# A change to a kernel

A Trainium2 kernel in Tile. Each change is traced through the code before it is run; then its result is given, and at the end why.

## The inputs

From the reference program:

~~~python
D_MODEL = 1024
BATCH = 1
SEQ = 512
DEPTH = 2
HEAD_DIM = 64
BLOCK_Q = 128
ROPE_THETA = 10000.0
EPS = 1e-6
N_BRANCH = 3
FOX_HEADS = 8
FOX_WIDTH = FOX_HEADS * HEAD_DIM
DSA_HEADS = 8
DSA_WIDTH = DSA_HEADS * HEAD_DIM
DSA_KV_RANK = 128
IDX_HEADS = 8
IDX_DIM = 64
DSA_TOPK_MAX = 256
SB_HEADS = 8
SB_WIDTH = SB_HEADS * HEAD_DIM
IN_SIZES = (FOX_WIDTH, FOX_WIDTH, FOX_WIDTH, FOX_HEADS, FOX_WIDTH,
            DSA_WIDTH, DSA_KV_RANK, IDX_HEADS * IDX_DIM, IDX_DIM, IDX_HEADS, DSA_WIDTH,
            SB_WIDTH, SB_WIDTH, SB_WIDTH, SB_WIDTH,
            N_BRANCH * D_MODEL)
N_IN = sum(IN_SIZES)
kernel_name = "hybrid_fox_dsa_stickbreak_gated_block"
_drawn_inputs = setup_inputs
def setup_inputs(seed: int = 0) -> dict:
    key = jax.random.key(seed)
    ks = jax.random.split(key, 16)
    nrm = lambda k, shape, s: jax.random.normal(k, shape, jnp.float32) * s
    D = D_MODEL
    x = nrm(ks[0], (BATCH, SEQ, D), 1.0)
    c = nrm(ks[1], (BATCH, D), 1.0)
    offsets = jax.random.randint(ks[2], (BATCH, 1), 0, SEQ, dtype=jnp.int32)
    positions = jnp.arange(SEQ, dtype=jnp.int32)[None, :] + offsets
    return {
        "x": x,
        "c": c,
        "positions": positions,
        "w_ada": nrm(ks[3], (DEPTH, D, 3 * D), 0.5 * D ** -0.5),
        "b_ada": nrm(ks[4], (DEPTH, 3 * D), 0.02),
        "g_norm": 1.0 + nrm(ks[5], (DEPTH, D), 0.02),
        "w_in": nrm(ks[6], (DEPTH, D, N_IN), D ** -0.5),
        "b_fgt": 2.0 + nrm(ks[7], (DEPTH, FOX_HEADS), 0.5),
        "g_kv": 1.0 + nrm(ks[8], (DEPTH, DSA_KV_RANK), 0.02),
        "w_kv_up": nrm(ks[9], (DEPTH, DSA_KV_RANK, 2 * HEAD_DIM), DSA_KV_RANK ** -0.5),
        "w_br_fox": nrm(ks[10], (DEPTH, FOX_WIDTH, D), FOX_WIDTH ** -0.5),
        "w_br_dsa": nrm(ks[11], (DEPTH, DSA_WIDTH, D), DSA_WIDTH ** -0.5),
        "w_br_sb": nrm(ks[12], (DEPTH, SB_WIDTH, D), SB_WIDTH ** -0.5),
        "w_out": nrm(ks[13], (DEPTH, D, D), D ** -0.5),
        "g_final": 1.0 + nrm(ks[14], (D,), 0.02),
    }
def setup_inputs(seed=0):
    import zlib
    import numpy as np
    out = dict(_drawn_inputs(seed))
    spreads = {}
    factors = {'b_ada': 4.034, 'g_norm': 8.0, 'b_fgt': 2.985, 'g_kv': 8.0, 'g_final': 2.876}
    for name, (base, spread) in spreads.items():
        noise = np.random.default_rng([zlib.crc32(name.encode()), seed]).standard_normal(out[name].shape)
        drawn = base * np.exp(spread * noise) if base else spread * noise
        out[name] = __import__('jax').numpy.asarray(drawn.astype(out[name].dtype))
    for name, factor in factors.items():
        out[name] = (out[name] * factor).astype(out[name].dtype)
    return out
~~~

## The kernel

This version passes the check below. Parts that the changes do not touch are left out, as marked.

~~~python
from contextlib import ExitStack
from collections import deque
from itertools import chain
import numpy as np
import concourse.bass as bass
import concourse.tile as tile
from concourse import mybir
from concourse.masks import make_identity
from concourse._compat import with_exitstack
F32 = mybir.dt.float32
F32R = mybir.dt.float32r
I32 = mybir.dt.int32
AF = mybir.ActivationFunctionType
ALU = mybir.AluOpType
P = 128
D = 1024
S = 512
KC = D // P
NB = S // P
NH = 8
HD = 64
DEPTH = 2
EPS = 1e-6
BIG = 1.0e30
SENT = -2.0e38
NEG = -3.0e38
O_FQ, O_FK, O_FV, O_FF, O_FG = 0, 512, 1024, 1536, 1544
O_DQ, O_DCKV, O_DIQ, O_DIK, O_DG = 2056, 2568, 2696, 3208, 3280
O_SQ, O_SK, O_SV, O_SG, O_MERGE = 3792, 4304, 4816, 5328, 5840
NSM = 208
class Trunk:
    def __init__(self, ctx, tc, args):
        self.tc = tc
        self.nc = tc.nc
        self.a = args
        self.sb = ctx.enter_context(tc.tile_pool(name="sb", bufs=1))
        self.pp = ctx.enter_context(tc.tile_pool(name="pp", bufs=1, space=bass.MemoryType.PSUM))
        self.dr = ctx.enter_context(tc.tile_pool(name="dr", bufs=1, space=bass.MemoryType.DRAM))
        self.n = 0
        self.now = 0.0
        self.threads = []
        self.ready = {}
    def t(self, shape, dt, tag, bufs=1):
        self.n += 1
        return self.sb.tile(shape, dt, tag=tag, name=f"{tag}_{self.n}", bufs=bufs)
    def ps(self, tag, shape=(P, 512)):
        self.n += 1
        bufs = {"g": 3, "s": 2, "t": 2, "a": 1}[tag]
        return self.pp.tile(list(shape), F32, tag="p" + tag, name=f"p{tag}_{self.n}", bufs=bufs)
    def mm(self, o, s, m, first, last):
        self.now += int(np.prod(m.shape[1:])) / 2400.0
        self.nc.tensor.matmul(o, s, m, start=first, stop=last, skip_group_check=True)
    def tp(self, o, i, n=P):
        self.now += 0.109
        self.nc.tensor.transpose(o, i, self.ident[:n, :n])
    def mark(self, key, us=0.0):
        self.ready[key] = self.now + us
    def has(self, *key):
        return lambda: self.ready.get(key, 1e9) <= self.now
    def spawn(self, gen, us=0.0):
        self.threads.append([self.now + us, gen])
    def poll(self):
        for th in list(self.threads):
            w = th[0]
            if w() if callable(w) else w <= self.now:
                r = next(th[1], None)
                if r is None:
                    self.threads.remove(th)
                else:
                    th[0] = r if callable(r) else self.now + r
    def go(self, stream):
        wait, more, idle = None, True, 0
        while more or self.threads:
            t = self.now
            self.poll()
            if wait is None or wait():
                wait = next(stream, False)
                more = wait is not False
                wait = wait or (None if more else (lambda: False))
            if self.now == t:
                self.now += 0.1
                idle += 1
                assert idle < 5000, list(self.ready)
            else:
                idle = 0
    def hi(self, out, in_, scale=1.0):
        self.nc.scalar.activation(out, in_, AF.Copy, scale=scale)
    def lo(self, out, in_, hi, scale=None):
        if scale is None:
            self.nc.vector.tensor_tensor(out, in_, hi.bitcast(F32), ALU.subtract)
        else:
            self.nc.vector.scalar_tensor_tensor(out, in_, scale, hi.bitcast(F32), ALU.mult, ALU.subtract)
    def load(self, src, kc):
        raw = self.t([P, 1024], F32, "raw", 2)
        n = src.shape[1]
        v = raw[:, : kc * n].rearrange("p (k n) -> p k n", k=kc)
        self.nc.sync.dma_start(v, src.rearrange("(k p) n -> p k n", p=P))
        return v
    def split(self, v):
        _, a, b = v.shape
        wh = self.t([P, 1024], F32R, "wh", 4)[:, : a * b].rearrange("p (k n) -> p k n", k=a)
        wl = self.t([P, 1024], F32R, "wl", 4)[:, : a * b].rearrange("p (k n) -> p k n", k=a)
        self.hi(wh, v)
        self.lo(wl, v, wh)
        return wh, wl
    def mm3(self, ps, sh, sl, mh, ml, first, last):
        self.mm(ps, sh, mh, first, False)
        self.mm(ps, sh, ml, False, False)
        self.mm(ps, sl, mh, False, last)
    def gemm_a(self, ps, w, x, ks=range(KC), ts=slice(0, S)):
        wh, wl = w
        xh, xl = x
        for k in ks:
            self.mm3(ps[:, ts], wh[:, k, :], wl[:, k, :], xh[:, k, ts], xl[:, k, ts], k == 0, k == KC - 1)
            yield
    def gemm_b(self, ps, ws, n, tbs, ks=range(KC)):
        for i, tb in enumerate(tbs):
            sl = slice(tb * P, tb * P + P)
            o = ps[:, i * n:(i + 1) * n]
            for k in ks:
                wh, wl = ws[k // 4]
                hh, hl = self.hH[:, k, sl], self.hL[:, k, sl]
                self.mm(o, hh, wh[:, k % 4, :], k == 0 and i == 0, False)
                self.mm(o, hh, wl[:, k % 4, :], False, False)
                self.mm(o, hl, wh[:, k % 4, :], False, k == KC - 1)
                yield
    def win(self, l, col, n):
        return self.a["w_in"][l, :, col:col + n]
    def a_unit(self, l, col):
        return self.split(self.load(self.win(l, col, P), KC))
    def b_unit(self, l, col):
        return [self.split(self.load(self.a["w_in"][l, j * 512:(j + 1) * 512, col:col + 256], 4)) for j in range(2)]
    def a_gemm(self, l, col, post):
        w = self.a_unit(l, col)
        ps = self.ps("g")
        yield from self.gemm_a(ps, w, (self.hH, self.hL))
        post(ps)
    def b_gemm(self, l, col, tbs, post):
        ws = self.b_unit(l, col)
        for i in range(0, len(tbs), 2):
            ps = self.ps("g")
            yield from self.gemm_b(ps, ws, 256, tbs[i:i + 2])
            post(i // 2, ps)
    def setup(self):
        nc, a = self.nc, self.a
        self.ident = self.t([P, P], F32, "ident")
        make_identity(nc, self.ident)
        self.ones = self.t([P, 1], F32, "ones")
        nc.gpsimd.memset(self.ones, 1.0)
        self.mhalf = self.t([P, 4], F32, "mhalf")
        nc.gpsimd.memset(self.mhalf, -0.5)
        self.pen0 = self.t([P, P], F32, "pen0")
        nc.gpsimd.memset(self.pen0, 0.0)
        nc.gpsimd.affine_select(self.pen0, self.pen0, [[-1, P]], ALU.is_ge, BIG, base=0, channel_multiplier=1)
        prm = self.t([P, P], F32, "tmp", 2)
        row = lambda ap: ap.rearrange("(k p) -> k p", p=P)
        nc.sync.dma_start(prm[0:8, :], row(a["c"][0]))
        nc.sync.dma_start(prm[8:24, :], a["g_norm"].rearrange("l (k p) -> (l k) p", p=P))
        nc.sync.dma_start(prm[24:72, :], a["b_ada"].rearrange("l (k p) -> (l k) p", p=P))
        nc.sync.dma_start(prm[72:80, :], row(a["g_final"]))
        pt = self.ps("t")
        self.tp(pt[:, :80], prm[:80, :], 80)
        self.prm = self.t([P, 80], F32, "prm")
        nc.vector.tensor_copy(self.prm, pt[:, :80])
        th = self.t([P, 8], F32, "th")
        nc.scalar.activation(th, self.prm[:, 0:8], AF.Tanh, scale=0.5)
        self.sc = self.t([P, 8], F32, "sc")
        nc.vector.scalar_tensor_tensor(self.sc, th, 1.0, self.prm[:, 0:8], ALU.add, ALU.mult)
        nc.vector.tensor_scalar(self.sc, self.sc, 0.5, None, ALU.mult)
        self.bf = []
        for l in range(DEPTH):
            b = self.t([NH, 1], F32, f"bf{l}")
            nc.scalar.dma_start(b, a["b_fgt"][l, :].unsqueeze(1))
            self.bf.append(b)
    def rope_tables(self):
# ... lines 176 to 196 left out
        for quarter, dst, neg in ((0.25, self.C, 0), (0.0, self.Sg, 1)):
# ... lines 198 to 207 left out
            nc.vector.tensor_scalar(dst[:, :, :half], dst[:, :, half:], -1.0 if neg else 1.0, None, ALU.mult)
    def ada_sum(self, l, part, b, w, acc, v, j, k):
        nc = self.nc
        if k == 0:
            nc.vector.tensor_scalar(acc, v[:, j, :], self.sc[:, 0:1], None, ALU.mult)
        else:
            nc.vector.scalar_tensor_tensor(acc, v[:, j, :], self.sc[:, k:k + 1], acc, ALU.mult, ALU.add)
    def ada_end(self, l, part, b, w, acc, m, tag):
        nc = self.nc
        n = w // P
        pt = self.ps(tag)
        for j in range(n):
            self.mm(pt[:, j:j + 1], acc[:, j * P:(j + 1) * P], self.ones, True, True)
        c = slice(b * n, b * n + n)
        base = 24 + 24 * l + 8 * part + n * b
        nc.vector.tensor_tensor(m[:, c], pt[:, 0:n], self.prm[:, base:base + n], ALU.add)
        if part == 1:
            g = 8 + 8 * l + n * b
            nc.vector.scalar_tensor_tensor(m[:, c], m[:, c], 1.0, self.prm[:, g:g + n], ALU.add, ALU.mult)
        if part == 2:
            nc.vector.tensor_scalar(m[:, c], m[:, c], 0.25, None, ALU.mult)
    def ada(self, l, part, out, gap):
        out[part] = m = self.t([P, 8], F32, f"mod{part}", 2)
        for b in range(4):
            acc = self.t([P, 256], F32, "ada")
            for q in range(2):
                src = self.a["w_ada"][l, q * 512:(q + 1) * 512, part * D + b * 256:part * D + b * 256 + 256]
                v = self.load(src, 4)
                for j in range(4):
                    self.ada_sum(l, part, b, 256, acc, v, j, 4 * q + j)
                yield gap
            self.ada_end(l, part, b, 256, acc, m, "t")
        self.mark(("ada", l, part), 2.0)
    def ada_first(self, b):
        accs = [self.t([P, 512], F32, "fm", 2) for _ in range(2)]
        for k in range(KC):
            for part in (1, 0):
                v = self.t([P, 1, 512], F32, "y", 8)
                col = part * D + b * 512
                self.nc.sync.dma_start(v[:, 0, :], self.a["w_ada"][0, k * P:(k + 1) * P, col:col + 512])
                self.ada_sum(0, part, b, 512, accs[part], v, 0, k)
        return accs
    def rstd(self, out, ssq, n):
        nc = self.nc
        nc.vector.tensor_scalar(out, ssq, 1.0 / n, EPS, ALU.mult, ALU.add)
        nc.gpsimd.tensor_tensor(out, out, self.mhalf[:, :out.shape[1]], ALU.pow)
    def load_x(self):
        xt = []
        for j in range(2):
            v = self.t([P, 2, D], F32, "vs", 2)
            self.nc.sync.dma_start(v, self.a["x"][0, j * 256:(j + 1) * 256, :].rearrange("(t p) d -> p t d", p=P))
            xt.append(v)
        return xt
# ... lines 261 to 264 left out
        for tb in range(NB):
# ... lines 266 to 277 left out
    def rows(self, r, tag, tbs):
        rb = self.ps(tag)
        for i, tb in enumerate(tbs):
            self.tp(rb[:, i * P:(i + 1) * P], r[:, tb:tb + 1].to_broadcast([P, P]))
        return rb
    def new_h(self):
        self.hH = self.t([P, KC, S], F32R, "hH")
        self.hL = self.t([P, KC, S], F32R, "hL")
    def make_h(self, xc, rb, gs, shift, ks, ts):
        nc = self.nc
        n = ts.stop - ts.start
        for k in ks:
            t = self.t([P, S], F32, "tm", 2)[:, :n]
            nc.vector.scalar_tensor_tensor(t, xc[k][:, ts], gs[:, k:k + 1], rb[:, :n], ALU.mult, ALU.mult)
            nc.scalar.activation(self.hH[:, k, ts], t, AF.Identity, bias=shift[:, k:k + 1])
            nc.vector.scalar_tensor_tensor(self.hL[:, k, ts], t, shift[:, k:k + 1], self.hH[:, k, ts].bitcast(F32),
                                           ALU.add, ALU.subtract)
    def rope(self, outs, x, cb, sb):
        nc = self.nc
        _, n, _ = x.shape
        sw = lambda v: v.rearrange("p n (t f) -> p n t f", t=2)
        t1 = self.t([P, n, HD], F32, "rt1")
        t2 = self.t([P, n, HD], F32, "rt2")
        nc.vector.tensor_tensor(t1, x, cb, ALU.mult)
        nc.vector.tensor_tensor(sw(t2), sw(x)[:, :, ::-1, :], sw(sb), ALU.mult)
        for o in outs:
            nc.vector.tensor_tensor(o, t1, t2, ALU.add)
    def stack_q(self, q, ps, odd, scale):
        a = slice(64, 128) if odd else slice(0, 64)
        b = slice(0, 64) if odd else slice(64, 128)
        self.hi(q[a, :], ps[a, :], scale)
        self.lo(q[b, :], ps[a, :], q[a, :], scale)
    def stack_k(self, src, tags=(("kh", 5), ("kl", 3))):
        pt = self.ps("t")
        for tb in range(NB):
            self.tp(pt[:, tb * P:(tb + 1) * P], src[:, tb, :])
        kh, kl = [self.t([P, S], F32R, *x) for x in tags]
        self.hi(kh, pt)
        self.lo(kl, pt, kh)
        return kh, kl
    def small_load(self, l, j):
        raw = self.t([P, 4, NSM], F32, "raw", 2)
        for dst, col, n in ((0, O_DCKV, 128), (128, O_DIK, 72), (200, O_FF, 8)):
            self.nc.sync.dma_start(raw[:, :, dst:dst + n],
                                   self.a["w_in"][l, j * 512:(j + 1) * 512, col:col + n].rearrange("(k p) n -> p k n", p=P))
        return self.split(raw)
    def small_take(self, sms, ps):
        sms.append(self.t([P, 2, NSM], F32, "tm", 2))
        self.nc.scalar.copy(sms[-1], ps[:, :2 * NSM].rearrange("p (t n) -> p t n", t=2))
    def small_post(self, l, sms):
# ... lines 328 to 338 left out
        for tb in range(NB):
# ... lines 340 to 342 left out
        self.rstd(r, ssq, P)
        kn = self.t([P, NB, P], F32, "tmp", 2)
        for tb in range(NB):
            nc.vector.scalar_tensor_tensor(kn[:, tb, :], sm[tb][:, 0:P], r[:, tb:tb + 1], gkv, ALU.mult, ALU.mult)
        ik = self.t([P, NB, P], F32, "tmp", 2)
        for u in range(2):
            v = ik[:, 2 * u:2 * u + 2, :]
            self.rope([v[:, :, 0:64], v[:, :, 64:128]], sms[u][:, :, 128:192],
                      self.C[:, 2 * u:2 * u + 2, :], self.Sg[:, 2 * u:2 * u + 2, :])
        iw = self.t([P, NB, NH], F32, "iw")
        for u in range(2):
            nc.vector.tensor_scalar(iw[:, 2 * u:2 * u + 2, :], sms[u][:, :, 192:200], float(NH ** -0.5), float(HD ** -0.5),
                                    ALU.mult, ALU.mult)
        self.iw = iw
        pt = self.ps("t")
        for tb in range(NB):
            self.tp(pt[:NH, tb * P:(tb + 1) * P], sm[tb][:, 200:208])
        z = self.t([NH, S], F32, "fm", 2)
        w = self.t([NH, S], F32, "fm", 2)
        nc.scalar.activation(z, pt[:NH, :], AF.Identity, bias=self.bf[l])
        nc.scalar.activation(w, z, AF.Abs)
        nc.scalar.activation(w, w, AF.Sigmoid)
        nc.scalar.activation(w, w, AF.Ln)
        nc.vector.scalar_tensor_tensor(z, z, 0.0, w, ALU.min, ALU.add)
        nc.vector.tensor_tensor_scan(w, z, z, 0.0, ALU.add, ALU.bypass)
        self.frow = []
        for j in range(2):
            fr = self.t([P, S], F32, "mix", 8)
            nc.scalar.dma_start(fr[0:P:32, :], w[4 * j:4 * j + 4, :])
            self.frow.append(fr)
        yield 8.0
        pt = self.ps("t")
        for tb in range(NB):
            self.tp(pt[:, tb * P:(tb + 1) * P], kn[:, tb, :])
        nh = self.t([P, S], F32R, "y", 8)
        nl = self.t([P, S], F32R, "y", 8)
        self.hi(nh, pt)
        self.lo(nl, pt, nh)
        yield 3.0
        self.ik = self.stack_k(ik, (("y", 8), ("y", 8)))
        self.mark(("ik", l), 3.0)
        ps = self.ps("a")
        for tb in range(NB):
            s = slice(tb * P, tb * P + P)
            for i, (x, y) in enumerate(((nh, wh), (nh, wl), (nl, wh))):
                self.mm(ps[:, s], x[:, s], y, i == 0, i == 2)
        kv = ps.rearrange("p (t c) -> p t c", t=NB)
        dv = self.t([P, NB, 192], F32R, "dvs")
        self.hi(dv[:, :, 0:64], kv[:, :, 64:128])
        self.hi(dv[:, :, 128:192], kv[:, :, 64:128])
        self.lo(dv[:, :, 64:128], kv[:, :, 64:128], dv[:, :, 0:64])
        self.dv = dv
        dk = self.t([P, NB, P], F32, "tmp", 2)
        self.rope([dk[:, :, 0:64], dk[:, :, 64:128]], kv[:, :, 0:64], self.C, self.Sg)
        yield 5.0
        self.dk = self.stack_k(dk)
    def rope_bank(self, ps, tbs, qs, off, scale, key):
        rs = []
        for i, tb in enumerate(tbs):
            r = self.t([P, 4, HD], F32, "rq", 3)
            sh = [P, 4, HD]
            self.rope([r], ps[:, i * 256:(i + 1) * 256].rearrange("p (h d) -> p h d", h=4),
                      self.C[:, tb:tb + 1, :].to_broadcast(sh), self.Sg[:, tb:tb + 1, :].to_broadcast(sh))
            rs.append(r)
        yield 3.0
        n = len(tbs) * P
        pt = self.ps("t")
        for i, r in enumerate(rs):
            for j in range(2):
                self.tp(pt[:, j * n + i * P:j * n + (i + 1) * P], r[:, 2 * j:2 * j + 2, :].rearrange("p h d -> p (h d)"))
        if not qs:
            qs += [self.t([P, S], F32R, "qst", 6) for _ in range(4)]
        for h in range(4):
            j = h // 2
            self.stack_q(qs[h][:, off:off + n], pt[:, j * n:(j + 1) * n], h % 2, scale)
        if key:
            self.mark(key, 3.0)
    def rope_q(self, l, col, tbs, scale, qs, key):
        def post(i, ps):
            last = 2 * i + 2 >= len(tbs)
            self.spawn(self.rope_bank(ps, tbs[2 * i:2 * i + 2], qs, 2 * i * P, scale, key if last else None))
        yield from self.b_gemm(l, col, tbs, post)
    def indexer(self, l, iqs):
        nc = self.nc
        self.score = [None] + [self.t([P, (b + 1) * P], F32, f"score{b}") for b in range(1, NB)]
        yield self.has("ik", l)
        kh, kl = self.ik
        for h in range(NH):
            if h % 4 == 0:
                yield self.has("iq", l, h // 4)
            q = iqs[h // 4][h % 4]
            for b in range(1, NB):
                n = (b + 1) * P
                ps = self.ps("s")
                st = q[:, (b - 1) * P:b * P]
                self.mm(ps[:, :n], st, kh[:, :n], True, False)
                self.mm(ps[:, :n], st, kl[:, :n], False, True)
                r = self.t([P, 512], F32, "tmp", 2)
                nc.scalar.activation(r[:, :n], ps[:, :n], AF.Relu)
                s = self.score[b]
                w = self.iw[:, b, h:h + 1]
                if h == 0:
                    nc.vector.tensor_scalar(s, r[:, :n], w, None, ALU.mult)
                else:
                    nc.vector.scalar_tensor_tensor(s, r[:, :n], w, s, ALU.mult, ALU.add)
                yield IDX_GAP
            self.mark(("ix", l, h))
        for b in range(1, NB):
            d = self.score[b][:, b * P:(b + 1) * P]
            nc.gpsimd.affine_select(d, d, [[-1, P]], ALU.is_ge, NEG, base=0, channel_multiplier=1)
        yield from self.topk()
    def topk(self):
        nc = self.nc
        for b in range(1, NB):
            s = self.score[b]
            for _ in range(16):
                m8 = self.t([P, 8], F32, "m8", 2)
                nc.vector.max(m8, s)
                nc.vector.match_replace(s, m8, s, SENT)
                yield TOPK_GAP
            nc.vector.tensor_scalar(s, s, SENT, BIG, ALU.not_equal, ALU.mult)
    def softmax_block(self, ps, bias, n, b, den):
        nc = self.nc
        p = self.t([P, n], F32, f"pr{b}", 1 + (b != 1))
        nm = self.t([P, 1], F32, "nm", 4)
        nc.vector.tensor_tensor_reduce(p, ps[:, :n], bias, 1.0, 3.0e38, ALU.add, ALU.min, nm)
        nc.scalar.activation(p, p, AF.Exp, bias=nm, scale=-1.0, accum_out=den)
        return p
    def fox_block(self, h, b, q, kh, kl, hr, den):
        nc = self.nc
        n = (b + 1) * P
        part = 32 * (h % 4)
        fm = self.t([P, 512], F32, "fm", 2)
        nc.gpsimd.partition_broadcast(fm[:, :n], self.frow[h // 4][part:part + 1, :n])
        d = fm[:, b * P:n]
        nc.gpsimd.affine_select(d, d, [[-1, P]], ALU.is_ge, BIG, base=0, channel_multiplier=1)
        ps = self.ps("s")
# ... lines 480 to 482 left out
        return self.softmax_block(ps, fm[:, :n], n, b, den[:, b:b + 1])
    def dsa_block(self, b, q, den):
        kh, kl = self.dk
        n = (b + 1) * P
        ps = self.ps("s")
        st = q[:, b * P:n]
        self.mm(ps[:, :n], st, kh[:, :n], True, False)
        self.mm(ps[:, :n], st, kl[:, :n], False, True)
        pen = self.pen0 if b == 0 else self.score[b]
        return self.softmax_block(ps, pen, n, b, den[:, b:b + 1])
    def sb_block(self, b, q, kh, kl, hr):
# ... lines 494 to 496 left out
        ps = self.ps("s")
# ... lines 498 to 500 left out
        s = self.t([P, n], F32, f"pr{b}", 1 + (b != 1))
        nc.scalar.activation(u[:, :n], ps[:, :n], AF.Sigmoid, scale=-1.0)
        nc.scalar.activation(s, ps[:, :n], AF.Sigmoid)
        nc.gpsimd.affine_select(u[:, c], u[:, c], [[-1, P]], ALU.is_ge, 1.0, base=-1, channel_multiplier=1)
        nc.gpsimd.affine_select(s[:, c], s[:, c], [[-1, P]], ALU.is_ge, 0.0, base=-1, channel_multiplier=1)
        rev = u[:, :n][:, ::-1]
        nc.vector.tensor_tensor_scan(rev, rev, rev, 1.0, ALU.mult, ALU.bypass)
        nc.vector.tensor_tensor(s[:, :n - 1], s[:, :n - 1], u[:, 1:n], ALU.mult)
        return s
    def head(self, l, kind, h, y, den, block, vst, done):
        pr = []
        for b in range(NB):
            pr.append(block(b))
            yield QK_GAP
        self.mark(("qk", l, kind, h))
        yield SM_GAP
        yield lambda: not self.av_busy
        self.av_busy = True
        av = self.ps("a")
        th, tl = {}, {}
        for kb in range(NB + 1):
            if kb < NB:
                n = (NB - kb) * P
                pt = self.ps("t")
                for qb in range(kb, NB):
                    self.tp(pt[:, (qb - kb) * P:(qb - kb + 1) * P], pr[qb][:, kb * P:(kb + 1) * P])
                th[kb] = self.t([P, 512], F32R, "pt", 4)
                tl[kb] = self.t([P, 512], F32R, "pt", 4)
                self.hi(th[kb][:, :n], pt[:, :n])
                self.lo(tl[kb][:, :n], pt[:, :n], th[kb][:, :n])
            if kb:
                k = kb - 1
                n = (NB - k) * P
                self.mm(av[:, k * P:], vst(k), th[k][:, :n], k == 0, False)
                self.mm(av[:, k * P:], vst(k), tl[k][:, :n], False, k == NB - 1)
            if kb < NB:
                yield AV_GAP
        self.av_busy = False
        self.take_av(y, h % 2, av)
        if h % 2:
            self.spawn(done())
    def gate_tile(self, ps):
        nc = self.nc
        th = self.t([P, S], F32, "tmp", 2)
        nc.scalar.activation(th, ps, AF.Tanh, scale=0.5)
        g = self.t([P, S], F32, "gt", 2)
        nc.vector.scalar_tensor_tensor(g, th, 1.0, ps, ALU.add, ALU.mult)
        return g
    def take_av(self, y, o, av):
        nc = self.nc
        a = slice(64 * o, 64 * o + 64)
        b = slice(64 - 64 * o, 128 - 64 * o)
        nc.scalar.copy(y[a, :], av[b, :])
        nc.vector.tensor_tensor(y[a, :], y[a, :], av[a, :], ALU.add)
    def finish_pair(self, l, kind, p, gs, y, den, ys, wait):
        nc = self.nc
        g = gs[p]
        if den is not None:
            nc.vector.reciprocal(den, den)
            dx = self.t([P, NB, 2, HD], F32, "tmp", 2)
            nc.gpsimd.tensor_copy(dx, den.rearrange("p j b -> p b j").unsqueeze(3).to_broadcast([P, NB, 2, HD]))
            yield 5.0
            rp = self.ps("t")
            for b in range(NB):
                self.tp(rp[:, b * P:(b + 1) * P], dx[:, b, :, :].rearrange("p j d -> p (j d)"))
            nc.vector.tensor_tensor(g, g, rp, ALU.mult)
        nc.vector.tensor_tensor(y, y, g, ALU.mult)
        if wait:
            yield wait
        yh = self.t([P, S], F32R, "y", 8)
        yl = self.t([P, S], F32R, "y", 8)
        self.hi(yh, y)
        self.lo(yl, y, yh)
        ys[p] = (yh, yl)
        self.mark((kind, l, "y", p), 4.0)
    def values(self, l, col, u, out, key):
        nc = self.nc
        out[u] = vs = self.t([P, NB, 4 * P], F32R, "vs", 2)
        def post(i, ps):
            pv = ps.rearrange("p (a b d) -> p a b d", a=4, b=2)
            dst = vs[:, 2 * i:2 * i + 2, :].rearrange("p t (a b d) -> p (t a) b d", a=2, b=4)
            self.hi(dst[:, :, 0::3, :], pv)
            self.lo(dst[:, :, 1:3, :], pv, dst[:, :, 0::3, :])
            if i:
                self.mark(key, 3.0)
        yield from self.b_gemm(l, col + u * 256, range(NB), post)
    def pair_q(self, ps, scale, q):
        for o in range(2):
            q.append(self.t([P, S], F32R, "qst", 6))
            self.stack_q(q[-1], ps, o, scale)
    def pair_k(self, ps, k):
        kl = self.t([P, S], F32R, "kl", 3)
        for o in range(2):
            a = slice(64 * o, 64 * o + 64)
            b = slice(64 - 64 * o, 128 - 64 * o)
            kh = self.t([P, S], F32R, "kh", 5)
            self.hi(kh[a, :], ps[a, :])
            self.hi(kh[b, :], ps[a, :])
            self.lo(kl[a, :], ps[a, :], kh[a, :])
            k.append(kh)
        k.append(kl)
    def pair(self, l, kind, cols, p, scale, st):
        q, k = st[p] = ([], [])
        yield from self.a_gemm(l, cols[0] + p * P, lambda ps: self.pair_q(ps, scale, q))
        yield from self.a_gemm(l, cols[1] + p * P, lambda ps: self.pair_k(ps, k))
        self.mark((kind, l, "pair", p), 3.0)
    def silu(self, l, col, p, gs):
        def post(ps):
            gs[p] = self.gate_tile(ps)
        yield from self.a_gemm(l, col + p * P, post)
    def gate(self, l, b, m, th):
        yield from self.a_gemm(l, O_MERGE + b * D + m * P,
                               lambda ps: self.nc.scalar.activation(th, ps, AF.Tanh, scale=0.5))
    def merge(self, l, b, m, wname, ys, th, wb):
        nc = self.nc
        if m % 2 == 0:
            wb[:] = self.split(self.load(self.a[wname][l, :, m * P:m * P + 256], 4))
        py = self.ps("g")
        wh, wl = wb
        c = slice((m % 2) * P, (m % 2) * P + P)
        for k in range(4):
            self.mm3(py, wh[:, k, c], wl[:, k, c], ys[k][0], ys[k][1], k == 0, k == 3)
            yield
        nc.vector.scalar_tensor_tensor(th, th, 1.0, py, ALU.add, ALU.mult)
        if b:
            e = nc.gpsimd if b == 2 else nc.vector
            e.tensor_tensor(self.mix[m], self.mix[m], th, ALU.add)
    def project(self, l, gate, out, st):
        nc = self.nc
        last = l + 1 == DEPTH
        mH = self.t([P, KC, S], F32R, "hH")
        mL = self.t([P, KC, S], F32R, "hL")
        for m in range(KC):
            self.hi(mH[:, m, :], self.mix[m])
            self.lo(mL[:, m, :], self.mix[m], mH[:, m, :])
        xc = st["xc"] = []
        acc = self.t([P, S], F32, "fm", 2)
        r = st["r"] = self.t([P, NB], F32, "rstd", 2)
        rows = [self.t([P, 2, D], F32, "vs", 2) for _ in range(2)] if last else None
        wu, pss, xrs = {}, {}, {}
        nh = 4
        def rest(m, ts):
            ps, xn = pss[m][:, ts], xc[m][:, ts]
            nc.vector.scalar_tensor_tensor(xn, ps, gate[:, m:m + 1], xrs[m][:, ts], ALU.mult, ALU.add)
# ... lines 645 to 661 left out
            if m == KC - 1:
# ... lines 663 to 682 left out
                self.mark(("h", l + 1, u), 0.0)
        for half in (None, 0, 1):
            for m in (range(KC - nh) if half is None else range(KC - nh, KC)):
                ts = slice(0, S) if half is None else slice(half * 256, half * 256 + 256)
                if not half:
                    wu[m] = self.split(self.load(self.a["w_out"][l, :, m * P:(m + 1) * P], KC))
                    xrs[m] = self.t([P, S], F32, "yf", 4)
                    nc.scalar.dma_start(xrs[m], self.xd[m])
                    xc.append(self.t([P, S], F32, "mix", 8))
                    pss[m] = self.ps("s" if m > 4 and m % 2 else "g")
                yield from self.gemm_a(pss[m], wu[m], (mH, mL), range(KC), ts)
                self.spawn(rest(m, ts))
    def opening(self, l, fox, st, gs, xc, mod):
        q, k = st[0] = ([], [])
        sms = []
        h = (self.hH, self.hL) if l else None
        sps = [self.ps("s") for _ in range(2)]
        if l == 0:
            self.new_h()
            h = (self.hH, self.hL)
            accs = self.ada_first(0)
            for part in (1, 0):
                self.ada_end(0, part, 0, 512, accs[part], mod[part], "a")
            whole = slice(0, S)
            rb = self.rows(st["r"], "t", range(NB))
            self.make_h(xc, rb, mod[1], mod[0], range(4), whole)
            ws = [self.small_load(0, 0)]
            wu = [self.a_unit(0, c) for c in fox]
            pss = [self.ps("g") for _ in wu]
            accs = self.ada_first(1)
            for part in range(2):
                if part:
                    for p in (1, 0):
                        self.ada_end(0, p, 1, 512, accs[p], mod[p], "a")
                    self.make_h(xc, rb, mod[1], mod[0], range(4, 8), whole)
                    ws.append(self.small_load(0, 1))
                    for j in range(KC):
                        self.tc.keep_in_program_order(self.nc.sync.dma_start(self.xd[j], xc[j]))
                ks = range(4 * part, 4 * part + 4)
                for u in range(2):
                    yield from self.gemm_b(sps[u], ws, NSM, (2 * u, 2 * u + 1), ks)
                    if part:
                        self.small_take(sms, sps[u])
                if part:
                    self.spawn(self.small_post(l, sms), 2.0)
                for w, ps in zip(wu, pss):
                    yield from self.gemm_a(ps, w, h, ks)
        else:
            ws = [self.small_load(l, j) for j in range(2)]
            wu = [self.a_unit(l, c) for c in fox[:2]]
            pss = [self.ps("g") for _ in range(2)]
            for u in range(2):
                if u:
                    yield self.has("h", l, 1)
                ts = slice(u * 256, u * 256 + 256)
                yield from self.gemm_b(sps[u], ws, NSM, (2 * u, 2 * u + 1))
                self.small_take(sms, sps[u])
                if u:
                    self.spawn(self.small_post(l, sms), 2.0)
                for w, ps in zip(wu, pss):
                    yield from self.gemm_a(ps, w, h, range(KC), ts)
            wu.append(self.a_unit(l, fox[2]))
            pss.append(self.ps("g"))
            yield from self.gemm_a(pss[2], wu[2], h)
        self.pair_q(pss[0], -0.125, q)
        self.pair_k(pss[1], k)
        gs[0] = self.gate_tile(pss[2])
        self.mark(("fox", l, "pair", 0), 3.0)
    def attention(self, l, L):
        hr = lambda o: slice(64 * o, 64 * o + 64)
        self.av_busy = False
        self.spawn(self.indexer(l, L["iq"]))
        for kind, scale, period in (("fox", -0.125, FOX_T), ("sb", 0.125, SB_T), ("dsa", -0.125, DSA_T)):
            st, gs, ys = L[kind]
            den = y = None
            for h in range(NH):
                p, o = h // 2, h % 2
                if kind == "dsa":
                    yield self.has("dq", l, h // 4)
                    q = L["dq"][h // 4][h % 4]
                    vst = lambda kb, o=o: self.dv[:, kb, 64 * o:64 * o + P]
                else:
                    yield self.has(kind, l, "pair", p)
                    yield self.has("v" + kind, l, h // 4)
                    q, k = st[p][0][o], st[p][1]
                    vst = lambda kb, h=h, vs=L["v" + kind]: vs[h // 4][:, kb, (h % 4) * P:(h % 4 + 1) * P]
                if o == 0:
                    y = self.t([P, S], F32, "yf", 4)
                    den = None if kind == "sb" else self.t([P, 2, NB], F32, "den", 2)
                if kind == "fox":
                    block = lambda b, h=h, q=q, k=k, o=o, d=den[:, o, :]: self.fox_block(h, b, q, k[o], k[2], hr(o), d)
                elif kind == "sb":
                    block = lambda b, q=q, k=k, o=o: self.sb_block(b, q, k[o], k[2], hr(o))
                else:
                    block = lambda b, q=q, d=den[:, o, :]: self.dsa_block(b, q, d)
                wait = {"fox": None, "sb": self.has("merged", l, 0), "dsa": self.has("merged", l, 2)}[kind]
                done = lambda kind=kind, p=p, gs=gs, y=y, den=den, ys=ys, wait=wait: self.finish_pair(
                    l, kind, p, gs, y, den, ys, wait)
                self.spawn(self.head(l, kind, h, y, den, block, vst, done))
                yield period
    def later(self, l, mod, nxt):
        parts = [(l, 2, mod)] + ([(l + 1, 0, nxt), (l + 1, 1, nxt)] if l + 1 < DEPTH else [])
        for ll, part, out in parts:
            yield from self.ada(ll, part, out, 400.0 / (8 * len(parts)))
    def layer(self, l, xc, mod, nxt, out, carry):
        fox, sb = (O_FQ, O_FK, O_FG), (O_SQ, O_SK, O_SG)
        L = {k: ({}, {}, {}) for k in ("fox", "sb", "dsa")}
        L.update(iq=[[], []], dq=[[], []], vfox={}, vsb={})
        F, B, A = L["fox"], L["sb"], L["dsa"]
        F[0].update(r=carry.get("r"))
        yield from self.opening(l, fox, F[0], F[1], xc, mod)
        self.spawn(self.attention(l, L))
        self.spawn(self.later(l, mod, nxt), 40.0)
        diq = lambda u: self.rope_q(l, O_DIQ + u * 256, (1, 2, 3), 1.0, L["iq"][u], ("iq", l, u))
        dq = lambda u: self.rope_q(l, O_DQ + u * 256, range(NB), -0.125, L["dq"][u], ("dq", l, u))
        val = lambda kind, col, u: self.values(l, col, u, L["v" + kind], ("v" + kind, l, u))
        pair = lambda kind, cols, p, scale: self.pair(l, kind, cols, p, scale, L[kind][0])
        silu = lambda kind, col, p: self.silu(l, col, p, L[kind][1])
        self.mix = [None] * KC
        def gate0(m):
            self.mix[m] = self.t([P, S], F32, "mix", 8)
            yield from self.gate(l, 0, m, self.mix[m])
# ... lines 805 to 834 left out
        self.mark(("merged", l, 0))
        yield self.has("qk", l, "sb", 5)
        yield from dq(0)
        yield from silu("dsa", O_DG, 0)
        ths = [None] * KC
        def gate2(m):
            ths[m] = self.t([P, S], F32, "tm", 2)
            yield from self.gate(l, 2, m, ths[m])
        v1 = [None, None]
        def gate1(m):
            if m % 4 == 0:
                v1[m // 4] = self.t([P, 4, S], F32, "vs", 2)
            yield from self.gate(l, 1, m, v1[m // 4][:, m % 4, :])
        yield from gate2(0)
        yield from gate1(0)
        for p in range(4):
            yield self.has("sb", l, "y", p)
        for m in range(KC):
            if m + 1 < KC:
                yield from gate2(m + 1)
            if m == 1:
                yield from silu("dsa", O_DG, 1)
            if m == 3:
                yield self.has("qk", l, "dsa", 1)
                yield from dq(1)
            if m == 6:
                yield from silu("dsa", O_DG, 2)
            yield from self.merge(l, 2, m, "w_br_sb", B[2], ths[m], wb)
        self.mark(("merged", l, 2))
        for m in range(1, KC):
            if m == 3:
                yield from silu("dsa", O_DG, 3)
            yield from gate1(m)
        for p in range(4):
            yield self.has("dsa", l, "y", p)
        for m in range(KC):
            yield from self.merge(l, 1, m, "w_br_dsa", A[2], v1[m // 4][:, m % 4, :], wb)
        yield self.has("ada", l, 2)
        if l + 1 < DEPTH:
            yield self.has("ada", l + 1, 0)
            yield self.has("ada", l + 1, 1)
        carry["mod"] = nxt
        yield from self.project(l, mod[2], out, carry)
        if l + 1 < DEPTH:
            yield self.has("h", l + 1, 0)
    def program(self, out):
        xt = self.load_x()
        mod = {part: self.t([P, 8], F32, f"mod{part}", 2) for part in (0, 1)}
        xc, r = self.first_x(xt)
        self.rope_tables()
        carry = {"r": r}
        for l in range(DEPTH):
            nxt = {}
            yield from self.layer(l, xc, mod, nxt, out, carry)
            xc, mod = carry["xc"], nxt
    def run(self, out):
        self.xd = self.dr.tile([KC, P, S], F32, name="xd")
        with self.tc.manual_schedule(engines={mybir.EngineType.PE}):
            self.setup()
            self.go(self.program(out))
IDX_GAP, TOPK_GAP = 1.3, 1.0
QK_GAP, SM_GAP, AV_GAP = 1.6, 2.0, 1.8
FOX_T, SB_T, DSA_T = 17.0, 15.0, 17.0
@with_exitstack
def trunk_kernel(ctx: ExitStack, tc: tile.TileContext, args, out):
    Trunk(ctx, tc, args).run(out)
_INS = ["x", "c", "positions", "w_ada", "b_ada", "g_norm", "w_in", "b_fgt", "g_kv", "w_kv_up",
        "w_br_fox", "w_br_dsa", "w_br_sb", "w_out", "g_final"]
_OUTS = [((1, S, D), "float32")]
def kernel(**inputs):
    import numpy as _np
    import concourse.bacc as _bacc
# ... lines 907 to 911 left out
    for name in _INS:
        a = _np.ascontiguousarray(inputs[name])
        if a.dtype.kind in "iu":
            a = a.astype(_np.int64)
        arrays[f"in_{name}_dram"] = a
        args[name] = nc.dram_tensor(f"in_{name}_dram", a.shape, _mybir.dt.from_np(a.dtype), kind="ExternalInput").ap()
    outs = []
    for i, (shape, dtype) in enumerate(_OUTS):
        dt = _mybir.dt.from_np(_np.dtype(dtype))
        outs.append(nc.dram_tensor(f"out_{i}_dram", shape, dt, kind="ExternalOutput").ap())
# ... lines 922 to 927 left out
~~~

## The check

Each version is built for the chip and then run in the instruction-level simulator with its race detector on. The run must end, and the outputs must be finite and agree with the reference within bounds. A version can fail by a data race, a semaphore race, a deadlock, NaN or inf, wrong values, a read of memory that it has not written, or a refusal by the build. The simulator fills memory that was never written with NaN and refuses most reads of bytes that still belong to an earlier tile. Tile gives a tile its slot at its first write; tiles of one tag take their slots in the order in which the code first writes them, while other ready work may be reordered; a deadlock over slots is found when the kernel is built. The race detector takes semaphore waits and drains, with what follows from them, as order. Queue order serves between TensorE's matmuls and transposes, except in the row-tile case below; on another engine it does not order a compute instruction's write after an earlier compute instruction's read, whatever the distance. It also counts as data races, when nothing orders them, two engines on one PSUM bank and 32-partition quadrant, reads included; two matmuls from different row tiles of one tiling mode into one bank and quadrant; and two Pool instructions in which different Q7 cores both read or both write the same 16 partitions, the cores being counted from each operand's start partition. A wait on an engine's compute instruction covers its earlier compute instructions. Most reads of SBUF or PSUM bytes last written under another tensor's name are refused, padding included.

## Change 1, to the kernel above

~~~diff
--- before.py
+++ after.py
@@ -40,6 +40,7 @@
         self.now = 0.0
         self.threads = []
         self.ready = {}
+        self.tfree = [0.0, 0.0]
     def t(self, shape, dt, tag, bufs=1):
         self.n += 1
         return self.sb.tile(shape, dt, tag=tag, name=f"{tag}_{self.n}", bufs=bufs)
@@ -68,6 +69,9 @@
                     self.threads.remove(th)
                 else:
                     th[0] = r if callable(r) else self.now + r
+    def bank(self, us):
+        yield lambda: min(self.tfree) <= self.now
+        self.tfree[self.tfree.index(min(self.tfree))] = self.now + us
     def go(self, stream):
         wait, more, idle = None, True, 0
         while more or self.threads:
@@ -236,6 +240,7 @@
                 for j in range(4):
                     self.ada_sum(l, part, b, 256, acc, v, j, 4 * q + j)
                 yield gap
+            yield from self.bank(1.0)
             self.ada_end(l, part, b, 256, acc, m, "t")
         self.mark(("ada", l, part), 2.0)
     def ada_first(self, b):
@@ -354,12 +359,20 @@
             nc.vector.tensor_scalar(iw[:, 2 * u:2 * u + 2, :], sms[u][:, :, 192:200], float(NH ** -0.5), float(HD ** -0.5),
                                     ALU.mult, ALU.mult)
         self.iw = iw
+        yield 8.0
+        pt = self.ps("t")
+        for tb in range(NB):
+            self.tp(pt[:, tb * P:(tb + 1) * P], kn[:, tb, :])
+        nh = self.t([P, S], F32R, "y", 8)
+        nl = self.t([P, S], F32R, "y", 8)
+        self.hi(nh, pt)
+        self.lo(nl, pt, nh)
         pt = self.ps("t")
         for tb in range(NB):
             self.tp(pt[:NH, tb * P:(tb + 1) * P], sm[tb][:, 200:208])
         z = self.t([NH, S], F32, "fm", 2)
         w = self.t([NH, S], F32, "fm", 2)
-        nc.scalar.activation(z, pt[:NH, :], AF.Identity, bias=self.bf[l])
+        self.tc.keep_in_program_order(nc.scalar.activation(z, pt[:NH, :], AF.Identity, bias=self.bf[l]))
         nc.scalar.activation(w, z, AF.Abs)
         nc.scalar.activation(w, w, AF.Sigmoid)
         nc.scalar.activation(w, w, AF.Ln)
@@ -370,14 +383,6 @@
             fr = self.t([P, S], F32, "mix", 8)
             nc.scalar.dma_start(fr[0:P:32, :], w[4 * j:4 * j + 4, :])
             self.frow.append(fr)
-        yield 8.0
-        pt = self.ps("t")
-        for tb in range(NB):
-            self.tp(pt[:, tb * P:(tb + 1) * P], kn[:, tb, :])
-        nh = self.t([P, S], F32R, "y", 8)
-        nl = self.t([P, S], F32R, "y", 8)
-        self.hi(nh, pt)
-        self.lo(nl, pt, nh)
         yield 3.0
         self.ik = self.stack_k(ik, (("y", 8), ("y", 8)))
         self.mark(("ik", l), 3.0)
@@ -395,6 +400,7 @@
         dk = self.t([P, NB, P], F32, "tmp", 2)
         self.rope([dk[:, :, 0:64], dk[:, :, 64:128]], kv[:, :, 0:64], self.C, self.Sg)
         yield 5.0
+        yield from self.bank(3.0)
         self.dk = self.stack_k(dk)
     def rope_bank(self, ps, tbs, qs, off, scale, key):
         rs = []
@@ -404,7 +410,8 @@
             self.rope([r], ps[:, i * 256:(i + 1) * 256].rearrange("p (h d) -> p h d", h=4),
                       self.C[:, tb:tb + 1, :].to_broadcast(sh), self.Sg[:, tb:tb + 1, :].to_broadcast(sh))
             rs.append(r)
-        yield 3.0
+        yield ROPE_GAP
+        yield from self.bank(6.5)
         n = len(tbs) * P
         pt = self.ps("t")
         for i, r in enumerate(rs):
@@ -457,7 +464,7 @@
             s = self.score[b]
             for _ in range(16):
                 m8 = self.t([P, 8], F32, "m8", 2)
-                nc.vector.max(m8, s)
+                self.tc.keep_in_program_order(nc.vector.max(m8, s))
                 nc.vector.match_replace(s, m8, s, SENT)
                 yield TOPK_GAP
             nc.vector.tensor_scalar(s, s, SENT, BIG, ALU.not_equal, ALU.mult)
@@ -507,9 +514,11 @@
         nc.vector.tensor_tensor_scan(rev, rev, rev, 1.0, ALU.mult, ALU.bypass)
         nc.vector.tensor_tensor(s[:, :n - 1], s[:, :n - 1], u[:, 1:n], ALU.mult)
         return s
-    def head(self, l, kind, h, y, den, block, vst, done):
+    def head(self, l, kind, h, prev, y, den, block, vst, done):
         pr = []
         for b in range(NB):
+            if b == 1 and prev:
+                yield self.has("t", *prev)
             pr.append(block(b))
             yield QK_GAP
         self.mark(("qk", l, kind, h))
@@ -520,6 +529,7 @@
         th, tl = {}, {}
         for kb in range(NB + 1):
             if kb < NB:
+                yield from self.bank(2.5)
                 n = (NB - kb) * P
                 pt = self.ps("t")
                 for qb in range(kb, NB):
@@ -528,6 +538,8 @@
                 tl[kb] = self.t([P, 512], F32R, "pt", 4)
                 self.hi(th[kb][:, :n], pt[:, :n])
                 self.lo(tl[kb][:, :n], pt[:, :n], th[kb][:, :n])
+                if kb == 1:
+                    self.mark(("t", l, kind, h))
             if kb:
                 k = kb - 1
                 n = (NB - k) * P
@@ -554,12 +566,14 @@
         nc.vector.tensor_tensor(y[a, :], y[a, :], av[a, :], ALU.add)
     def finish_pair(self, l, kind, p, gs, y, den, ys, wait):
         nc = self.nc
+        yield lambda: p in gs
         g = gs[p]
         if den is not None:
             nc.vector.reciprocal(den, den)
             dx = self.t([P, NB, 2, HD], F32, "tmp", 2)
-            nc.gpsimd.tensor_copy(dx, den.rearrange("p j b -> p b j").unsqueeze(3).to_broadcast([P, NB, 2, HD]))
+            nc.scalar.copy(dx, den.rearrange("p j b -> p b j").unsqueeze(3).to_broadcast([P, NB, 2, HD]))
             yield 5.0
+            yield from self.bank(2.0)
             rp = self.ps("t")
             for b in range(NB):
                 self.tp(rp[:, b * P:(b + 1) * P], dx[:, b, :, :].rearrange("p j d -> p (j d)"))
@@ -623,8 +637,7 @@
             yield
         nc.vector.scalar_tensor_tensor(th, th, 1.0, py, ALU.add, ALU.mult)
         if b:
-            e = nc.gpsimd if b == 2 else nc.vector
-            e.tensor_tensor(self.mix[m], self.mix[m], th, ALU.add)
+            nc.vector.tensor_tensor(self.mix[m], self.mix[m], th, ALU.add)
     def project(self, l, gate, out, st):
         nc = self.nc
         last = l + 1 == DEPTH
@@ -695,6 +708,9 @@
     def opening(self, l, fox, st, gs, xc, mod):
         q, k = st[0] = ([], [])
         sms = []
+        def take_gate(ps):
+            gs[0] = self.gate_tile(ps)
+        post = (lambda ps: self.pair_q(ps, -0.125, q), lambda ps: self.pair_k(ps, k), take_gate)
         h = (self.hH, self.hL) if l else None
         sps = [self.ps("s") for _ in range(2)]
         if l == 0:
@@ -719,14 +735,16 @@
                     for j in range(KC):
                         self.tc.keep_in_program_order(self.nc.sync.dma_start(self.xd[j], xc[j]))
                 ks = range(4 * part, 4 * part + 4)
-                for u in range(2):
-                    yield from self.gemm_b(sps[u], ws, NSM, (2 * u, 2 * u + 1), ks)
-                    if part:
-                        self.small_take(sms, sps[u])
-                if part:
-                    self.spawn(self.small_post(l, sms), 2.0)
-                for w, ps in zip(wu, pss):
-                    yield from self.gemm_a(ps, w, h, ks)
+                for kc in ks:
+                    for u in range(2):
+                        yield from self.gemm_b(sps[u], ws, NSM, (2 * u, 2 * u + 1), (kc,))
+                    for i in range(3):
+                        yield from self.gemm_a(pss[i], wu[i], h, (kc,))
+            for u in range(2):
+                self.small_take(sms, sps[u])
+            self.spawn(self.small_post(l, sms), 2.0)
+            for i in range(2):
+                post[i](pss[i])
         else:
             ws = [self.small_load(l, j) for j in range(2)]
             wu = [self.a_unit(l, c) for c in fox[:2]]
@@ -735,22 +753,24 @@
                 if u:
                     yield self.has("h", l, 1)
                 ts = slice(u * 256, u * 256 + 256)
-                yield from self.gemm_b(sps[u], ws, NSM, (2 * u, 2 * u + 1))
+                for kc in range(KC):
+                    yield from self.gemm_b(sps[u], ws, NSM, (2 * u, 2 * u + 1), (kc,))
+                    for i in range(2):
+                        yield from self.gemm_a(pss[i], wu[i], h, (kc,), ts)
                 self.small_take(sms, sps[u])
                 if u:
                     self.spawn(self.small_post(l, sms), 2.0)
-                for w, ps in zip(wu, pss):
-                    yield from self.gemm_a(ps, w, h, range(KC), ts)
+                    for i in range(2):
+                        post[i](pss[i])
             wu.append(self.a_unit(l, fox[2]))
             pss.append(self.ps("g"))
             yield from self.gemm_a(pss[2], wu[2], h)
-        self.pair_q(pss[0], -0.125, q)
-        self.pair_k(pss[1], k)
-        gs[0] = self.gate_tile(pss[2])
+        post[2](pss[2])
         self.mark(("fox", l, "pair", 0), 3.0)
     def attention(self, l, L):
         hr = lambda o: slice(64 * o, 64 * o + 64)
         self.av_busy = False
+        prev = None
         self.spawn(self.indexer(l, L["iq"]))
         for kind, scale, period in (("fox", -0.125, FOX_T), ("sb", 0.125, SB_T), ("dsa", -0.125, DSA_T)):
             st, gs, ys = L[kind]
@@ -778,7 +798,8 @@
                 wait = {"fox": None, "sb": self.has("merged", l, 0), "dsa": self.has("merged", l, 2)}[kind]
                 done = lambda kind=kind, p=p, gs=gs, y=y, den=den, ys=ys, wait=wait: self.finish_pair(
                     l, kind, p, gs, y, den, ys, wait)
-                self.spawn(self.head(l, kind, h, y, den, block, vst, done))
+                self.spawn(self.head(l, kind, h, prev, y, den, block, vst, done))
+                prev = (l, kind, h)
                 yield period
     def later(self, l, mod, nxt):
         parts = [(l, 2, mod)] + ([(l + 1, 0, nxt), (l + 1, 1, nxt)] if l + 1 < DEPTH else [])
@@ -846,24 +867,25 @@
                 v1[m // 4] = self.t([P, 4, S], F32, "vs", 2)
             yield from self.gate(l, 1, m, v1[m // 4][:, m % 4, :])
         yield from gate2(0)
-        yield from gate1(0)
+        for m in range(G1):
+            yield from gate1(m)
         for p in range(4):
             yield self.has("sb", l, "y", p)
         for m in range(KC):
             if m + 1 < KC:
                 yield from gate2(m + 1)
+            if m == 2:
+                yield from silu("dsa", O_DG, 1)
             if m == 1:
-                yield from silu("dsa", O_DG, 1)
-            if m == 3:
                 yield self.has("qk", l, "dsa", 1)
                 yield from dq(1)
+            if m == 4:
+                yield from silu("dsa", O_DG, 2)
             if m == 6:
-                yield from silu("dsa", O_DG, 2)
+                yield from silu("dsa", O_DG, 3)
             yield from self.merge(l, 2, m, "w_br_sb", B[2], ths[m], wb)
         self.mark(("merged", l, 2))
-        for m in range(1, KC):
-            if m == 3:
-                yield from silu("dsa", O_DG, 3)
+        for m in range(G1, KC):
             yield from gate1(m)
         for p in range(4):
             yield self.has("dsa", l, "y", p)
@@ -892,9 +914,9 @@
         with self.tc.manual_schedule(engines={mybir.EngineType.PE}):
             self.setup()
             self.go(self.program(out))
-IDX_GAP, TOPK_GAP = 1.3, 1.0
-QK_GAP, SM_GAP, AV_GAP = 1.6, 2.0, 1.8
-FOX_T, SB_T, DSA_T = 17.0, 15.0, 17.0
+IDX_GAP, TOPK_GAP, ROPE_GAP = 1.3, 3.0, 5.0
+QK_GAP, SM_GAP, AV_GAP = 2.0, 2.0, 2.8
+FOX_T, SB_T, DSA_T, G1 = 15.0, 13.0, 14.0, 3
 @with_exitstack
 def trunk_kernel(ctx: ExitStack, tc: tile.TileContext, args, out):
     Trunk(ctx, tc, args).run(out)
~~~

### Trace

1. Hunks in order.
- `tfree`, `bank`: Python pacing state only.
- `ada`: `bank(1.0)` before `ada_end` (PSUM tag `pt`, 2 banks).
- `small_post`: the `kn` transposes, `nh`, `nl` and the 8.0 gap move ahead of the `z`/`w`/`frow` part; the `z` activation is kept in program order; `bank(3.0)` before `dk`.
- `rope_bank`: gap 5.0 plus `bank(6.5)`.
- `topk`: `max` kept in program order.
- `head`: `prev` gate, `bank(2.5)`, mark `("t", ...)`.
- `finish_pair`: waits for `p in gs`; the `dx` copy moves from Pool to ScalarE; `bank(2.0)`.
- `merge`: the add on `mix` is always VectorE.
- `opening`: k-interleaved GEMMs (tags `ps`, `pg`), earlier post-processing.
- `attention`: passes `prev`.
- `layer`: three early `gate1`, moved `silu`/`dq`.
- Gap constants.

2. Does `bank` hang the generator? It yields `lambda: min(self.tfree) <= self.now`, and `poll` re-tests it on each pass. Threads are tested in turn, so the second sees the first one's update. `now` grows by at least 0.1 per idle pass and reservations are at most 6.5, so the 5000-pass limit is far off. Closed.

3. k-interleaved accumulation. With `ks=(kc,)`, kc=0: i=0 issues start on `sps[u]` and clears the bank's bits; i=1 has no start and lands on clear bits, so it overwrites. kc=1..7 accumulate. The Trainium skill's PSUM page states exactly this: `first_mm` clears the whole bank's bits, not data, and a later write without it overwrites clear columns. The columns 0:208 and 208:416 are disjoint. `pss[i]` are separate banks. In layer 1, u=1, k=0 starts again on columns 256:512 and clears the bits of 0:256, but that half is complete after kc=7 of u=0. Values are kept.

4. Weight slots, `wh`/`wl` with 4. Layer 0: `ws[0]` and three `wu` make 4; `ws[1]` is the fifth, written after part 0. Part 0 runs kc=0..3, `ws[k // 4]` = `ws[0]`, all before `ws[1]` is made. Its slot returns. Layer 1: two `ws`, two `wu`; `wu[2]` comes after kc=7 of u=1. Closed.

5. Layer 1 needs `pg` banks sooner: `pss[0]` at kc=0, no longer after all of `gemm_b`. Could TensorE block on a bank whose release lies later in its own order? The release is the `xn` operation in `rest`, printed as its first line and spawned with no delay, so the next `poll` emits it. It needs no later TensorE work. Closed on the printed lines.

6. `frow` is now set about 2+8=10 after the small take; before it was 2. Can `fox_block` read an absent or previous-layer `self.frow`? Fox head 0 waits for `("vfox", l, 0)`. A four-block `b_gemm` is two times 8·2·3·256/2400 = 5.1, so 10.2, plus the 3.0 of the mark, hence 13.2 after `opening` at the earliest. In layer 1 the `wu[2]` GEMM adds 5.1. So `frow` comes first, unless lines 328 to 338 yield for longer; these lines are left out.

7. `tmp`, 2 slots, around `small_post`. Layer 0: `gate_tile` runs immediately after the spawn, so the order is th, kn, ik; th frees on its own. Layer 1: kn, ik at 2, th at 5.1; th waits for the kn transposes at about 10. Meanwhile `pss[2]` stays held. The next GEMMs take the banks of `pss[0]`, `pss[1]`, lasting until about 12.8, so the transposes are emitted before a third bank is demanded. They need only kn and a `pt` bank. `z` and `sm` still have their `tm` slots until read; the next printed `tm` user is `gate2`, far later.

8. `pr1` has one slot. Head h+1 writes it at b==1. The new gate `if b == 1 and prev` waits for `("t", l, kind, h)`, marked at kb==1, after transposes of `pr[1]` for kb=0 and 1, its only two readers. The key tuples agree between `has("t", *prev)` and `mark`. The head's older waits do not depend on a later head, so the chain ends.

9. Av bank `pa`, one slot. `small_post` uses it for kv at about 13; head 0's av comes at 13.2 plus four 2.0 gaps plus 2.0. kv is emitted whole without a yield. No interleaving.

10. Three early `gate1` write `v1[0]` (tag `vs`, 2 slots: vsb0, vsb1). They can hold up to three `pg` banks until vsb0 is free, after sb head 3. The stream passed `has("qk", l, "sb", 5)`; by step 8 head 5 past b=1 means head 4 reached kb==1, which needs `av_busy` cleared by head 3. Head 3's matmuls therefore precede in TensorE order. `v1[1]` starts at m=4, after G1=3. Closed.

11. Moved dsa gates. `gt` has 2 slots and `tmp` 2. If silu 2 and silu 3 both came before the `dx` of dsa pair 0, their th tiles would hold `tmp` while waiting for `gt`: a cycle. From qk of dsa head 1, TensorE time to silu 2 is about 10.2+2.6+12.8+7.7+5.1+5.1 = 43, to silu 3 about 64. Head 1's av ends about 15 to 20 after that qk, then `dx` is emitted; pair 1 at about 45 to 50. Pair 0 is ahead of silu 2, so silu 2 finds a `gt` slot. Threads' TensorE work stretches both. No cycle.

12. `qst`, 6: `dq(1)` at m==1 follows qk of dsa head 1, so two of dq0's four are read; 2 held + 4 = 6. `dq(0)` after sb qk 5: pair 3's 2 + 4 = 6. `rq`, 3: two banks' r need 4; the fourth waits for the first bank's transposes, emitted 5.0 plus a short bank wait later, which depend only on the first two r.

13. The `dx` copy on ScalarE: SBUF fp32, partition plus three free dimensions with a zero step; the engine may read it. Tile orders it after the VectorE `reciprocal`. The `merge` add is plain VectorE SBUF work; both inputs start at partition 0. `p in gs` removes a possible missing key.

14. `keep_in_program_order` on `max` and on the `z` activation. Could a pinned instruction stand behind one that needs a later instruction? Before `z` stands `hi(nh, pt)`, which waits for nothing later than the kn transposes. For `max`, a waiting `rq` or `gt` write ahead of it is the concern; pacing emits their releases close by, but lines 805 to 834 are left out.

15. No certain fault appears. The riskiest new access is the write of `pr1` by the following head, closed by `yield self.has("t", *prev)`; the residual risk is a slot cycle at the build in left-out scheduling. Forecast: it passes.

Verdict before the run: it passes the check (chance of passing: 75 in 100).

### Result

The version passed the check.

## Why change 1 passed

A near version deadlocked:

~~~text
DeadlockException: Deadlock detected!
Tile ada_1090_4920 (needed by I-4923, InstTensorScalarPtr from kernel.py::216) is waiting for a slot of tag 'ada' of pool 'sb' (bufs=1); all of that tag's slots are held by ada_981_4443.
Tile pr1_1072_4845 (needed by I-4847, InstCustomDveAnt from kernel.py::475) is waiting for a slot of tag 'pr1' of pool 'sb' (bufs=1); all of that tag's slots are held by pr1_1012_4584.
Tile raw_1128_5066 (needed by I-5067, InstDMACopy from kernel.py::101) is waiting for a slot of tag 'raw' of pool 'sb' (bufs=2); all of that tag's slots are held by raw_1091_4921, raw_1126_5059.
[cut]
~~~

From that version to this one:

~~~diff
--- before.py
+++ after.py
@@ -515,7 +515,9 @@
         nc.vector.tensor_tensor(s[:, :n - 1], s[:, :n - 1], u[:, 1:n], ALU.mult)
         return s
-    def head(self, l, kind, h, y, den, block, vst, done):
+    def head(self, l, kind, h, prev, y, den, block, vst, done):
         pr = []
         for b in range(NB):
+            if b == 1 and prev:
+                yield self.has("t", *prev)
             pr.append(block(b))
             yield QK_GAP
@@ -537,4 +539,6 @@
                 self.hi(th[kb][:, :n], pt[:, :n])
                 self.lo(tl[kb][:, :n], pt[:, :n], th[kb][:, :n])
+                if kb == 1:
+                    self.mark(("t", l, kind, h))
             if kb:
                 k = kb - 1
@@ -767,4 +771,5 @@
         hr = lambda o: slice(64 * o, 64 * o + 64)
         self.av_busy = False
+        prev = None
         self.spawn(self.indexer(l, L["iq"]))
         for kind, scale, period in (("fox", -0.125, FOX_T), ("sb", 0.125, SB_T), ("dsa", -0.125, DSA_T)):
@@ -794,5 +799,6 @@
                 done = lambda kind=kind, p=p, gs=gs, y=y, den=den, ys=ys, wait=wait: self.finish_pair(
                     l, kind, p, gs, y, den, ys, wait)
-                self.spawn(self.head(l, kind, h, y, den, block, vst, done))
+                self.spawn(self.head(l, kind, h, prev, y, den, block, vst, done))
+                prev = (l, kind, h)
                 yield period
     def later(self, l, mod, nxt):
~~~

The place that could most easily break is tag `pr1`, which has one slot: `1 + (b != 1)` gives 1 for b == 1. Each head's block 1 writes a new `pr1` tile, while the previous head's tile is held until the transposes `pr[qb][:, kb * P:(kb + 1) * P]` for kb 0 and 1 have read it. Those sit on TensorE, whose order is the order in which the code issues them.

In the near version nothing made block 1 of a head follow the previous head's transposes. With `bank` delays and shorter periods it can be emitted first. The message shows the wait: `pr1_1072_4845` waits on `pr1_1012_4584` for an `InstCustomDveAnt`, with `ada` and `raw` tiles waiting too; the list is cut. Likely the waiting tile's later work in program order stood ahead of the transposes that would free the slot; the full cycle is not printed.

The lines `if b == 1 and prev:` and `yield self.has("t", *prev)`, with the mark at `kb == 1`, emit both transposes of the old tile before the new one is written. The deciding rule, a slot per first write in code order and a deadlock found at build, comes from the check and the message. The gate cannot starve: a head's transposes never wait for a later head.

On a chip. No chip run of this version is shown, and a pass in the simulator leaves that open.

The trace in hindsight. The forecast was right. Step 8 decided it: one `pr1` slot, two readers, and a mark placed after both. The result settles the doubts of steps 6, 11 and 14 for this build. Step 7 is false in giving `z` a `tm` slot: `z` and `w` have tag `fm`, and of these tiles only the `sms` tiles have tag `tm`. Step 9's "kv at about 13" follows from the spawn at 2.0 and the gaps 8.0 and 3.0 if lines 328 to 338 add no yield, which is not printed. Step 12's count of 4 for `rq` holds for `dq`, which has four blocks; for `diq`, with blocks (1, 2, 3), the banks need 2 and 1, so 3. Steps 5, 6, 7, 9 and 14 lean on left-out lines, and step 11 on estimated times.

To carry over. When pacing changes around a tag with one slot, check that every reader of the old tile is emitted before the work on its engine that needs the next tile of that tag, above all when the readers are on an engine kept in program order.
